# A change to a kernel

A Trainium2 kernel in raw Bass. Each change is traced through the code before it is run; then its result is given, and at the end why.

## The inputs

From the reference program:

~~~python
D_MODEL = 1024
BATCH = 1
SEQ = 256
DEPTH = 1
D_MIX = D_MODEL
MLA_HEADS = 8
MLA_NOPE = 64
MLA_ROPE = 32
MLA_V = 64
MLA_Q_RANK = 384
MLA_KV_RANK = 256
ROPE_BASE = 10000.0
MOBA_HEADS = 8
MOBA_HEAD_DIM = 64
MOBA_BLOCK = 256
MOBA_TOPK = 3
Q_BLOCK = 128
D_FF = 2816
FFN_RES = 0.5
EPS = 1e-6
NEG_INF = -1e30
IN_SPLITS = (MLA_Q_RANK, MLA_KV_RANK, MLA_ROPE,
             MOBA_HEADS * MOBA_HEAD_DIM, MOBA_HEADS * MOBA_HEAD_DIM, MOBA_HEADS * MOBA_HEAD_DIM)
D_IN = sum(IN_SPLITS)
D_CAT = MLA_HEADS * MLA_V + MOBA_HEADS * MOBA_HEAD_DIM
DEPTH_2 = 2
CHUNK = 64
N_MIXERS = 4
NORM_EPS = 1e-6
PLE_DIM = 256
SSD_D_INNER = 2 * D_MODEL
SSD_HEAD_DIM = 64
SSD_HEADS = SSD_D_INNER // SSD_HEAD_DIM
SSD_GROUPS = 4
SSD_HEADS_PER_GROUP = SSD_HEADS // SSD_GROUPS
SSD_STATE = 128
SSD_CONV = 4
SSD_CONV_DIM = SSD_D_INNER + 2 * SSD_GROUPS * SSD_STATE
SSD_IN_DIM = SSD_D_INNER + SSD_CONV_DIM + SSD_HEADS
RET_HEADS = 4
RET_QK_DIM = D_MODEL // RET_HEADS
DIFF_HEADS = 8
def setup_inputs(seed=0):
    out = dict(first_inputs(seed))
    for name, value in second_inputs(seed + 1).items():
        if name != "x":
            out[name + "_2"] = value
    return out
def setup_inputs(seed=0):
    import zlib
    import numpy as np
    out = dict(_drawn_inputs(seed))
    spreads = {}
    factors = {'ffn1_norm': 4.05,
     'mix_norm': 4.4,
     'mla_q_norm': 8.0,
     'mla_kv_norm': 8.0,
     'ffn2_norm': 5.013,
     'ffn_norm_2': 5.385,
     'ple_norm_2': 5.606,
     'ret_norm_2': 3.23}
    for name, (base, spread) in spreads.items():
        noise = np.random.default_rng([zlib.crc32(name.encode()), seed]).standard_normal(out[name].shape)
        drawn = base * np.exp(spread * noise) if base else spread * noise
        out[name] = __import__('jax').numpy.asarray(drawn.astype(out[name].dtype))
    for name, factor in factors.items():
        out[name] = (out[name] * factor).astype(out[name].dtype)
    return out
~~~

## The kernel

This version passes the check below. Parts that the changes do not touch are left out, as marked.

~~~python
from contextlib import ExitStack
import numpy as np
import concourse.bass as bass
from concourse import mybir
ALU = mybir.AluOpType
ACT = mybir.ActivationFunctionType
AX_X = mybir.AxisListType.X
F32 = mybir.dt.float32
F32R = mybir.dt.float32r
I32 = mybir.dt.int32
U32 = mybir.dt.uint32
P = 128
S = 256
NT = S // P
D = 1024
KD = D // P
# ... lines 17 to 19 left out
BANK = 512
FF = 2816
PAIRS = FF // (2 * P)
UNIT = 2048
RING = 4
HIGHS = 3
# ... lines 26 to 29 left out
LATENT = Q_RANK + KV_RANK + ROPE
# ... lines 31 to 41 left out
GROUP = DI // SSD_GROUPS
# ... lines 43 to 45 left out
for head in range(SSD_HEADS):
    if step < SSD_GROUPS * KD and head - 1 not in Z_DONE_AT:
        Z_STEP_OF_HEAD[head] = step
        step += 1
        if step % KD == 0:
            Z_DONE_AT[head] = step // KD - 1
assert step == SSD_GROUPS * KD
# ... lines 53 to 60 left out
EARLY_ROWS = 8
HEAD_AT = {3: 4, 4: 20, 5: 36, 6: 52, 7: 68}
HEAD_SLOTS = KD
PROJ_AT, PROJ_SLOTS = 92, 8
PAIRS_APART = 5
C_ID, C_TRI, C_STRI = 0, 128, 256
C_MASK = 384
C_MASKT = C_MASK + TRI
C_INV = C_MASKT + TRI
C_IOTA = C_INV + HALF
C_EPS = C_IOTA + TOPK
C_END = C_EPS + 1
R_DECAY = 0
R_COS = R_DECAY + RET_HEADS * TRI
R_SIN = R_COS + S
R_END = R_SIN + S
V_QN, V_KVN, V_DTB, V_ALOG, V_SKIP, V_END = 0, 384, 640, 672, 704, 736
(N_FFN1, N_MIX, N_FFN2, N_FINAL1, N_SSD, N_PEER0, N_PLE0, N_RET, N_PEER1, N_PLE1, N_FINAL) = range(11)
T_OF = {n: i for i, n in enumerate((N_FFN1, N_MIX, N_FFN2, N_SSD, N_PEER0, N_PLE0, N_RET, N_PEER1, N_PLE1))}
ROW_OF = {n: i for i, n in enumerate((N_FINAL1, N_PEER0, N_PEER1, N_FINAL))}
(E_FFN1, E_MIX, E_FFN2, E_SSD, E_RET) = range(5)
BUSY_BEFORE = {N_FFN1: 0, N_MIX: 3, N_FFN2: 3, N_SSD: 10, N_PEER0: 0, N_PEER1: 0}
WHOLE_NO = {n: i for i, n in enumerate(BUSY_BEFORE)}
TURN_BANK = 4
TILE_NO = {(n, t): NT * i + t for i, n in enumerate((N_PLE0, N_RET, N_PLE1)) for t in range(NT)}
TILE_BANKS = {N_PLE0: ((0, 1), (2, 3)), N_RET: ((4, 6), (5, 7)), N_PLE1: ((0, 1), (2, 3))}
HALF_KD = KD // 2
ADD_AT = PEER_HEADS * TOPK + 3
SQUARE_AT, SCALE_AT, TURN_AT, HIGH_AT = ADD_AT + 4, ADD_AT + 8, ADD_AT + 11, ADD_AT + 12
LOW_AT = HIGH_AT + HALF_KD
H_OF = {N_MIX: 1, N_FFN2: 2, N_FINAL1: 3, N_PEER0: 4, N_PLE0: 5, N_RET: 6, N_PEER1: 7, N_PLE1: 8, N_FINAL: 9}
U_FFN = 3 * PAIRS
U_MIX = 3 + 4 + 2 + 2 + 1 + 4
U_SSD = 1 + CONV_PAIRS + 8 + 8
U_PEER = 1 + 8
U_PLE = 4 + 1
U_RET = 8 + 8 + 8 + 8
A_FFN1 = 0
A_MIX = A_FFN1 + U_FFN
A_FFN2 = A_MIX + U_MIX
A_SSD = A_FFN2 + U_FFN
A_PEER0 = A_SSD + U_SSD
# ... lines 103 to 109 left out
SPLIT_NO = {u: i for i, u in enumerate(SPLIT_UNITS)}
# ... lines 111 to 138 left out
def build(nc, x, pos_row, pos_col, consts_d, ret_consts_d, vecs_d, gains_d, gain_cols_d, wide_d, units_d, conv_d, pt_d, uv0, uv1, out):
    with ExitStack() as ctx:
        def sb(name, shape, dt=F32):
            return ctx.enter_context(nc.sbuf_tensor(name, shape, dt))
        def sem(name):
            return ctx.enter_context(nc.semaphore(name))
# ... lines 145 to 151 left out
        xT = (sb("xT_hi", [P, KD, S], F32R),
              sb("xT_lo", [P, KD, S], F32R))
        lw, w_lo = twins("lw", [P, RING, UNIT])
        w_hi = sb("w_hi", [P, HIGHS, UNIT], F32R)
        gain = sb("gain", [P, 2, D])
        gain_col = sb("gain_col", [P, len(T_OF), KD])
        warm = sb("warm", [P, N_FINAL + 3])
# ... lines 159 to 193 left out
        def parts(offsets, name, *dims):
            return [region(offsets, f"{name}_{part}", *dims, place=arena_rounded) for part in ("hi", "lo")]
# ... lines 196 to 297 left out
        sel_i = sb("sel_i", [P, 2, TOPK])
        neg_top = sb("neg_top", [P, 1])
        exps = sb("exps", [P, TOPK])
        exp_sum = sb("exp_sum", [P, 1])
        exp_inv = sb("exp_inv", [P, 1])
        expert = [sb(f"expert{i}", [P, TOPK], U32) for i in range(2)]
        weight = [sb(f"weight{i}", [P, TOPK]) for i in range(2)]
        hid = [sb(f"hid{i}", [P, TOPK]) for i in range(2)]
        act_h = [sb(f"act_h{i}", [P, TOPK]) for i in range(2)]
        x_loaded = [sem(f"x_loaded{i}") for i in range(NT)]
        gain_col_loaded = sem("gain_col_loaded")
        consts_loaded = sem("consts_loaded")
        vecs_loaded = sem("vecs_loaded")
        pos_loaded = sem("pos_loaded")
        conv_loaded = sem("conv_loaded")
        pt_loaded = sem("pt_loaded")
        gain_loaded = [sem(f"gain_loaded{i}") for i in range(2)]
# ... lines 315 to 320 stand in the diff
        stored = sem("stored")
        dve_order = sem("dve_order")
        act_order = sem("act_order")
        h_ready = sem("h_ready")
        squared = sem("squared")
        root_ready = sem("root_ready")
        normed = sem("normed")
        turned = sem("turned")
        tile_turned = sem("tile_turned")
        tile_act = sem("tile_act")
        tile_dve = sem("tile_dve")
        first_tile = sem("first_tile")
        gate_first = sem("gate_first")
        xT_act = sem("xT_act")
        xT_dve = sem("xT_dve")
        silu_done = sem("silu_done")
        h_product = sem("h_product")
# ... lines 338 to 432 left out
        pT_low = sem("pT_low")
        def seg_of(i):
            return bank[i // 2 % 2][:, i % 2 * S:(i % 2 + 1) * S]
        block = ctx.enter_context(nc.Block())
        def wait_h(eng, n, t):
            if n == N_FFN1:
                eng.wait_ge(x_loaded[t], 16)
            elif n == N_SSD:
                eng.wait_ge(normed, 2 * N_FINAL1 + t + 1)
            else:
                eng.wait_ge(h_ready, 2 * (H_OF[n] - 1) + t + 1)
        def wait_gain(eng, n):
            eng.wait_ge(gain_loaded[ROW_OF[n] % 2], 16 * (ROW_OF[n] // 2 + 1))
        @block.sync
        def _(sp):
            def load_unit(u, slot, stored=0):
                sp.dma_start(lw[:, slot, :], units_d[u + stored]).then_inc(lw_loaded[slot], 16)
# ... lines 450 to 455 stand in the diff
                with sp.Fori(0, turns) as i:
                    for u in range(first, first + RING):
                        sp.wait_ge(lw_used, RING * i + (u - RING + 1))
                        load_unit(RING * i + u, u % RING, stored)
                for u in range(first + turns * RING, end):
                    sp.wait_ge(lw_used, u - RING + 1)
                    load_unit(u, u % RING, stored)
            loaded = RING
            for layer, first in enumerate((A_PLE0 + 1, A_PLE1 + 1)):
                if layer == 1:
                    load_units(loaded, A_RET)
                    load_units(A_RET, A_RET + 8, 8)
                    load_units(A_RET + 8, A_RET + 16, -8)
                    loaded = A_RET + 16
                load_units(loaded, first)
                sp.wait_ge(row_landed[SLOTS - 2], 16 * (layer + 1) * (ROWS * TOPK // SLOTS))
                loaded = first
            load_units(loaded, UNITS)
            for t in range(NT):
                sp.wait_ge(normed, 2 * N_FINAL + t + 1)
                sp.dma_start(out[t * P:(t + 1) * P], xn[:, t, :]).then_inc(stored, 16)
            sp.wait_ge(stored, NT * 16)
# ... lines 478 to 521 left out
            for j in range(1, peeled + 1):
                body(j, 0)
            with eng.Fori(0, (PAIRS - 1) // 4) as i:
                for e in range(4):
                    body(peeled + 1 + e, i)
        @block.scalar
        def _(act):
            n_act = [0]
            def link(ins):
                n_act[0] += 1
                ins.then_inc(act_order, 1)
                act.wait_ge(act_order, n_act[0])
            def copy(o, i):
                return nc.scalar.activation(o, i, ACT.Copy)
            units_split = [0]
            def high_part(u, i=0):
                no = SPLIT_NO[u]
# ... lines 539 to 544 stand in the diff
                    if u not in WHOLE:
                        high_part(u)
                units_split[0] = max(units_split[0], min(last, UNITS))
            def multiplied(n, ahead=AHEAD):
                split(n + ahead)
                act.wait_ge(lw_used, n)
            def load_gain(n):
                act.dma_start(gain[:, ROW_OF[n] % 2, :], gains_d[ROW_OF[n]].partition_broadcast(P)).then_inc(gain_loaded[ROW_OF[n] % 2], 16)
            def square_root_table(i):
# ... lines 554 to 559 stand in the diff
                for t in range(NT):
                    wait_h(act, n, t)
                    nc.scalar.activation(xn[:, t, :], h[:, t, :], ACT.Square, accum_out=ss[:, t:t + 1]).then_inc(squared, 1)
                    act.wait_ge(squared, NT * n + t + 1)
                    nc.scalar.activation(rt[:, t:t + 1], ss[:, t:t + 1], ACT.Sqrt, bias=eps, scale=1.0 / D).then_inc(root_ready, 1)
                split(ahead)
                if n == N_FFN1:
                    act.wait_ge(gain_col_loaded, 16)
                if n in T_OF:
                    for b in range(4):
                        act.wait_ge(turned, 4 * WHOLE_NO[n] + b + 1)
                        for e in range(2):
                            k = 2 * b + e
                            ins = nc.scalar.activation(xT[0][:, k, :], bank[TURN_BANK + b][:, e * S:(e + 1) * S], ACT.Identity,
                                                       scale=gain_col[:, T_OF[n], k:k + 1])
                        ins.then_inc(xT_act, 1)
            def sigmoid_table(i):
                nc.scalar.activation(warm[:, i:i + 1], ident[:, 0:1], ACT.Sigmoid)
            def root_tile(n, t):
# ... lines 579 to 581 left out
                nc.scalar.activation(rt[:, t:t + 1], ss[:, t:t + 1], ACT.Sqrt, bias=eps, scale=1.0 / D).then_inc(root_ready, 1)
            def high_tile(n, t, ks=range(KD)):
                for k in ks:
                    half, at = k // HALF_KD, k % HALF_KD
                    if at == 0:
                        act.wait_ge(tile_turned, 2 * TILE_NO[n, t] + half + 1)
                    ins = nc.scalar.activation(xT[0][:, k, t * P:(t + 1) * P], bank[TILE_BANKS[n][t][half]][:, at * P:(at + 1) * P],
# ... lines 589 to 591 left out
            def ffn(f):
                first = (A_FFN1, A_FFN2)[f]
                def silu(j, i=0):
                    act.wait_ge(lw_used, i * 12 + (first + (3 * j + 1 if j else 2)))
                    for ft in range(2):
                        nc.scalar.activation(sg[:, j % 2, ft, :], bank[2 * (j % 2) + ft][:, 0:S], ACT.Silu).then_inc(silu_done, 1)
# ... lines 598 to 614 left out
            def attention():
                multiplied(A_MIX + 3)
                copy(u1[:, 0, 0:LATENT // 2], bank[0][:, 0:LATENT // 2])
                copy(u1[:, 0, LATENT // 2:], bank[1][:, 0:LATENT // 2]).then_inc(latent_act, 1)
                for i in range(0, 4, 2):
                    multiplied(A_MIX + 3 + i + 1)
                    copy(mqkT[:, 2 * i:2 * i + 2, :], bank[4 + i][:, :].rearrange("p (k s) -> p k s", s=S)).then_inc(mqk_act, 1)
# ... lines 622 to 631 left out
                nc.scalar.activation(lrt[:, :, :], lms[:, :, :], ACT.Sqrt).then_inc(lat_root, 1)
                multiplied(A_MIX + 9)
                for t in range(NT):
                    copy(mv[:, t, :], bank[t][:, :]).then_inc(mv_act, 1)
                for i, n in enumerate((2, 2, 1)):
                    act.wait_ge(cT_done, i + 1)
                    copy(cT[0][:, 2 * i:2 * i + n, :], bank[2 + i][:, 0:n * S].rearrange("p (k s) -> p k s", s=S)).then_inc(cT_act, 1)
                multiplied(A_MIX + 11)
                for t in range(NT):
                    for c in range(2):
                        copy(q[:, t, 4 * c:4 * c + 4, :], bank[(5, 6, 7, 2)[2 * t + c]][:, 0:4 * QK].rearrange("p (h c) -> p h c", c=QK)).then_inc(q_act, 1)
                multiplied(A_MIX + 12)
                for t in range(NT):
                    for c in range(2):
                        src = bank[(0, 1, 3, 4)[2 * t + c]][:, :].rearrange("p (h c) -> p h c", c=NOPE + VD)
                        copy(kf[:, t, 4 * c:4 * c + 4, 0:NOPE], src[:, :, 0:NOPE]).then_inc(kv_act, 1)
                        copy(vv[:, t, 4 * c:4 * c + 4, :], src[:, :, NOPE:]).then_inc(kv_act, 1)
                for i in range(0, 8, 2):
                    act.wait_ge(qkT_done, i + 1)
                    dst = (qT, kT)[i // 4]
                    copy(dst[0:QK, 2 * (i % 4):2 * (i % 4) + 2, :], bank[i][0:QK, :].rearrange("p (h s) -> p h s", s=S)).then_inc(qkT_act, 1)
# ... lines 653 to 661 left out
                def probT_copy(g):
# ... lines 663 to 665 left out
                    copy(probT[:, g % SOFT_RING, :], bank[2 + g % 2][:, 0:TRI]).then_inc(pT_ready, 1)
# ... lines 667 to 672 left out
                for b in range(4):
                    act.wait_ge(catT_done, b + 1)
                    copy(xT[0][:, 2 * b:2 * b + 2, :], bank[b][:, :].rearrange("p (k s) -> p k s", s=S)).then_inc(catT_act, 1)
                split(A_FFN2 + AHEAD)
            def group_root(m, g):
                act.wait_ge(grp_mean, 4 * m + g + 1)
                nc.scalar.activation(grt[:, :, g:g + 1], gms[:, :, g:g + 1], ACT.Sqrt).then_inc(grp_root, 1)
            def group_turn(m):
                dst = (yT, roT)[m]
                for i in range(8):
                    act.wait_ge(yT_done, 8 * m + i + 1)
                    copy(dst[0][:, 2 * i:2 * i + 2, :], bank[TURN_BANKS[m][i]][:, :].rearrange("p (k s) -> p k s", s=S)).then_inc(yT_act, 1)
# ... lines 685 to 687 left out
            def ssd():
# ... lines 689 to 691 left out
                copy(dt_turned[0:SSD_HEADS, :], bank[6][0:SSD_HEADS, 0:S]).then_inc(dt_moved, 1)
# ... lines 693 to 715 left out
                def xs_copy(i):
                    act.wait_ge(xs_done, i + 1)
                    copy(xs[:, :, 2 * P * i:2 * P * (i + 1)], bank[4 + i % 2][:, :].rearrange("p (t n) -> p t n", t=NT)).then_inc(xs_ready, 1)
# ... lines 719 to 728 left out
                for g in range(SSD_GROUPS):
                    act.wait_ge(cb_done, g + 1)
                    copy(cb[:, g, :], bank[2 + g][:, 0:TRI]).then_inc(cb_ready, 1)
# ... lines 732 to 738 left out
                def gate(c):
                    act.wait_ge(lw_used, A_SSD + 1 + CONV_PAIRS + 2 * (c + 1))
                    for t in range(NT):
                        copy(z[:, t, c * BANK:(c + 1) * BANK], bank[6 + t][:, :]).then_inc(z_ready, 1)
                def silu(c):
                    act.wait_ge(z_ready, NT * (c + 1))
                    for t in range(NT):
                        part = z[:, t, c * BANK:(c + 1) * BANK]
                        nc.scalar.activation(part, part, ACT.Silu).then_inc(z_gated, 1)
# ... lines 748 to 774 left out
            def retention():
                for c in range(4):
                    multiplied(A_RET + 2 * (c + 1))
                    copy(rv[:, 0, c * BANK:(c + 1) * BANK], bank[4 + 2 * (c % 2)][:, :]).then_inc(rv_act, 1)
# ... lines 779 to 801 left out
            def peer_keys(layer):
# ... lines 803 to 805 left out
                copy(wide[:, :], lw[:, first % RING, :]).then_inc(lw_used, 1)
                act.dma_start(pt_whole, pt_d[:, layer]).then_inc(pt_loaded, 16)
            def peer(layer):
                first = (A_PEER0, A_PEER1)[layer]
                def queries(i):
# ... lines 811 to 813 left out
                    copy(pqT[:, i % 2], bank[4 + i % 2][:, :].rearrange("p (k s) -> p k s", s=S)).then_inc(pq_act, 1)
                def scores(i):
                    act.wait_ge(score_done, 8 * layer + i + 1)
                    src = bank[6 + i % 2][:, :].rearrange("p (t k) -> p t k", t=NT)
                    for t in ((slice(0, NT),) if i < 7 else (slice(0, 1), slice(1, 2))):
                        dst = score[:, 0:ROWS, :].rearrange("p (t r) k -> p t r k", t=NT)[:, t, i, :]
                        copy(dst, src[:, t, :]).then_inc(score_act, 1)
# ... lines 821 to 830 left out
                def beside(slot):
# ... lines 832 to 838 left out
                    if slot == PROJ_AT - 8:
                        split((A_PLE0, A_PLE1)[layer] + 1)
                        act.wait_ge(pt_loaded, 16 * (layer + 1))
                        copy(pT[0], pt_whole).then_inc(pT_high, 1)
                    if slot == SQUARE_AT:
                        root_tile((N_PLE0, N_PLE1)[layer], 0)
                    if HIGH_AT <= slot < HIGH_AT + KD:
# ... lines 846 to 856 left out
            def ple(layer):
# ... lines 858 to 884 left out
                if layer == 0:
                    high_tile(N_RET, 0, range(HALF_KD))
                    split(A_RET + 2)
                    high_tile(N_RET, 0, range(HALF_KD, KD))
# ... lines 889 to 896 left out
            norm(N_FFN1, A_FFN1 + 1)
# ... lines 898 to 902 left out
            load_gain(N_PEER0)
            ffn(0)
            norm(N_MIX)
            attention()
            norm(N_FFN2)
            ffn(1)
            norm(N_FINAL1)
            norm(N_SSD)
            load_gain(N_PEER1)
            ssd()
            norm(N_PEER0)
            peer_keys(0)
            peer(0)
            load_gain(N_FINAL)
            ple(0)
            retention()
            norm(N_PEER1)
            peer_keys(1)
            peer(1)
            ple(1)
        @block.vector
        def _(dve):
            n_dve = [0]
            V = nc.vector
            def link(ins):
                n_dve[0] += 1
                ins.then_inc(dve_order, 1)
                dve.wait_ge(dve_order, n_dve[0])
            units_split = [0]
            def low_part(u, i=0):
                no = SPLIT_NO[u]
                dve.wait_ge(hi_ready, i * 12 + (no + 1))
                V.tensor_tensor(w_lo[:, u % RING, :], lw[:, u % RING, :], w_hi[:, no % HIGHS, :].bitcast(F32),
                                ALU.subtract).then_inc(lo_ready, 1)
            def split(last):
                for u in range(units_split[0], min(last, UNITS)):
                    if u not in WHOLE:
                        low_part(u)
                units_split[0] = max(units_split[0], min(last, UNITS))
            def multiplied(n):
                split(n + AHEAD)
                dve.wait_ge(lw_used, n)
            def low_of(parts, ks, src):
                return V.tensor_tensor(parts[1][:, ks, :], src.rearrange("p (k s) -> p k s", s=S), parts[0][:, ks, :].bitcast(F32),
                                       ALU.subtract)
            def norm(n, ahead=0):
                for t in range(NT):
                    dve.wait_ge(root_ready, NT * n + t + 1)
                    link(V.reciprocal(rs[:, t:t + 1], rt[:, t:t + 1]))
                    if n in T_OF:
                        V.tensor_scalar(xn[:, t, :], h[:, t, :], rs[:, t:t + 1], None, ALU.mult).then_inc(normed, 1)
                    else:
                        dst = h if n == N_FINAL1 else xn
                        if t == 0:
                            wait_gain(dve, n)
                        V.scalar_tensor_tensor(dst[:, t, :], h[:, t, :], rs[:, t:t + 1], gain[:, ROW_OF[n] % 2, :],
                                               ALU.mult, ALU.mult).then_inc(normed, 1)
                split(ahead)
                if n in T_OF:
                    if n == N_FFN1:
                        dve.wait_ge(gain_col_loaded, 16)
                    for b in range(4):
                        dve.wait_ge(xT_act, 4 * WHOLE_NO[n] + b + 1)
                        for e in range(2):
                            k = 2 * b + e
                            ins = V.scalar_tensor_tensor(xT[1][:, k, :], bank[TURN_BANK + b][:, e * S:(e + 1) * S], gain_col[:, T_OF[n], k:k + 1],
                                                         xT[0][:, k, :].bitcast(F32), ALU.mult, ALU.subtract)
                        ins.then_inc(xT_dve, 1)
            def scale_tile(n, t):
                dve.wait_ge(root_ready, NT * n + t + 1)
                link(V.reciprocal(rs[:, t:t + 1], rt[:, t:t + 1]))
                if n == N_FINAL:
                    if t == 0:
                        wait_gain(dve, n)
                    V.scalar_tensor_tensor(xn[:, t, :], h[:, t, :], rs[:, t:t + 1], gain[:, ROW_OF[n] % 2, :],
                                           ALU.mult, ALU.mult).then_inc(normed, 1)
                else:
                    V.tensor_scalar(xn[:, t, :], h[:, t, :], rs[:, t:t + 1], None, ALU.mult).then_inc(normed, 1)
            def low_tile(n, t, ks=range(KD)):
                for k in ks:
                    half, at = k // HALF_KD, k % HALF_KD
                    if at == 0:
                        dve.wait_ge(tile_act, 2 * TILE_NO[n, t] + half + 1)
                    ins = V.scalar_tensor_tensor(xT[1][:, k, t * P:(t + 1) * P], bank[TILE_BANKS[n][t][half]][:, at * P:(at + 1) * P],
                                                 gain_col[:, T_OF[n], k:k + 1], xT[0][:, k, t * P:(t + 1) * P].bitcast(F32),
                                                 ALU.mult, ALU.subtract)
# ... lines 989 to 993 left out
            def add_to_h(sources, scale=None, last=True):
                for i, (b, t, c) in enumerate(sources):
                    part = h[:, t, c:c + BANK]
                    if scale is None:
                        ins = V.tensor_tensor(part, bank[b][:, :], part, ALU.add)
                    else:
                        ins = V.scalar_tensor_tensor(part, bank[b][:, :], scale, part, ALU.mult, ALU.add)
# ... lines 1001 to 1008 left out
            def ffn(f):
                first = (A_FFN1, A_FFN2)[f]
                def hidden(j, i=0):
                    pairs = PAIRS * f + j
                    for ft in range(2):
                        dve.wait_ge(silu_done, i * 8 + (2 * pairs + ft + 1))
                        if ft == 0 and pairs:
                            dve.wait_ge(hT_ready, i * 4 + pairs)
                        V.tensor_tensor(h_full[:, ft, :], sg[:, j % 2, ft, :], bank[2 * (j % 2) + ft][:, S:2 * S],
# ... lines 1018 to 1021 left out
                    V.tensor_tensor(hT[1][:, j % 2], h_full[:, :, :], hT[0][:, j % 2].bitcast(F32), ALU.subtract).then_inc(hT_ready, 1)
# ... lines 1023 to 1036 left out
            def positions():
# ... lines 1038 to 1045 left out
                for t, a, n in spans:
                    link(V.tensor_scalar(far[:, a:a + n], pos_hi[:, 0:n], pos_hi[:, S + t:S + t + 1], 65536.0, ALU.subtract, ALU.mult))
                    link(V.scalar_tensor_tensor(dist[:, a:a + n], pos_lo[:, 0:n], pos_lo[:, S + t:S + t + 1], far[:, a:a + n],
                                                ALU.subtract, ALU.add))
# ... lines 1050 to 1055 left out
                for part in parts + (float(2 * np.pi - sum(parts)),):
                    link(V.scalar_tensor_tensor(ang[:, :, :], turns[:, :, :], -part, ang[:, :, :], ALU.mult, ALU.add))
# ... lines 1058 to 1061 left out
            def rope(x1, x2, shape):
# ... lines 1063 to 1073 left out
                V.tensor_tensor(x1, tmp[0], tmp[1], ALU.subtract)
                return V.tensor_tensor(x2, tmp[2], tmp[3], ALU.add)
            def attention():
# ... lines 1077 to 1093 left out
                for i, n in enumerate((2, 2, 1)):
                    dve.wait_ge(cT_act, i + 1)
                    low_of(cT, slice(2 * i, 2 * i + n), bank[2 + i][:, 0:n * S]).then_inc(cT_dve, 1)
# ... lines 1097 to 1108 left out
                def normalise(m):
                    heads = slice(m * HEADS, (m + 1) * HEADS)
# ... lines 1111 to 1138 left out
                for b in range(4):
                    dve.wait_ge(catT_act, b + 1)
                    low_of(xT, slice(2 * b, 2 * b + 2), bank[b][:, :]).then_inc(catT_dve, 1)
# ... lines 1142 to 1148 left out
            def group_norm(m, g, src, gate):
# ... lines 1150 to 1153 left out
                for t in range(NT):
                    part = src[:, t, g * GROUP:(g + 1) * GROUP]
                    ins = V.scalar_tensor_tensor(part, part, grs[:, t, g:g + 1], wide[:, g * GROUP:(g + 1) * GROUP], ALU.mult, ALU.mult)
                    if gate is not None:
                        link(ins)
                        ins = V.tensor_tensor(part, part, gate[:, t, g * GROUP:(g + 1) * GROUP], ALU.mult)
                    ins.then_inc(grp_ready, 1)
            def group_out(m, src, gate=None):
                dst = (yT, roT)[m]
                def low(g):
                    for i in (2 * g, 2 * g + 1):
                        dve.wait_ge(yT_act, 8 * m + i + 1)
                        low_of(dst, slice(2 * i, 2 * i + 2), bank[TURN_BANKS[m][i]][:, :]).then_inc(yT_dve, 1)
# ... lines 1167 to 1180 left out
            def ssd():
# ... lines 1182 to 1191 left out
                link(V.scalar_tensor_tensor(rest, one, -1.0, e, ALU.add, ALU.subtract))
# ... lines 1193 to 1195 left out
                link(V.tensor_tensor(rest, log, rest, ALU.subtract))
                link(V.scalar_tensor_tensor(dt, raw, 0.0, rest, ALU.max, ALU.add))
                V.scalar_tensor_tensor(a, dt, -1.0, ssd_a[:, :].unsqueeze(1).to_broadcast([P, NT, SSD_HEADS]), ALU.mult, ALU.mult).then_inc(a_ready, 1)
                def cums():
# ... lines 1200 to 1202 left out
                    both, low = slice(0, 2 * SSD_HEADS), slice(SSD_HEADS, 2 * SSD_HEADS)
                    link(V.tensor_copy(cumT[both], bank[7][both, P:P + S]))
                    V.tensor_tensor(cumT[low], bank[7][low, P:P + S], cumT[low].bitcast(F32), ALU.subtract).then_inc(cum_ready, 1)
# ... lines 1206 to 1234 left out
                def carry(g):
                    part = slice(g * GROUP, (g + 1) * GROUP)
                    heads = slice(g * HEADS_OF_GROUP, (g + 1) * HEADS_OF_GROUP)
                    dve.wait_ge(carry_done, g + 1)
                    dve.wait_ge(skip_ready, NT)
                    link(V.tensor_tensor(by_head(carried[:, part]), by_head(bank[2 + g][:, :]),
                                         from_start[:, heads].unsqueeze(2).to_broadcast([P, HEADS_OF_GROUP, SSD_P]), ALU.mult))
                    V.tensor_tensor(y[:, 1, part], y[:, 1, part], carried[:, part], ALU.add).then_inc(carry_added, 1)
                def gate_y(g, tiles=range(NT)):
# ... lines 1244 to 1247 left out
                    for t in tiles:
                        part = y[:, t, g * GROUP:(g + 1) * GROUP]
                        link(V.tensor_tensor(part, bank[2 + 2 * (g % 2) + t][:, :], part, ALU.add))
                        V.tensor_tensor(part, part, z[:, t, g * GROUP:(g + 1) * GROUP], ALU.mult).then_inc(y_gated, 1)
# ... lines 1252 to 1272 left out
            def retention():
# ... lines 1274 to 1277 left out
                for i in range(8):
# ... lines 1279 to 1284 left out
                    V.tensor_tensor(dst[:, 2 * (i % 4), :], by_cos[:, 0, :], by_sin[:, 1, :], ALU.subtract)
# ... lines 1286 to 1304 left out
            def peer(layer):
# ... lines 1306 to 1312 left out
                def sums(of, n):
                    half = n // EARLY_ROWS
                    shape = [P, half, n, EARLY_ROWS]
                    return V.tensor_tensor(of[:, 0:n * n].rearrange("p (c a b) -> p c a b", c=half, a=n),
                                           top_v[:, 0, 0:n].unsqueeze(1).unsqueeze(3).to_broadcast(shape),
                                           top_v[:, 1, 0:n].rearrange("p (c b) -> p c b", c=half).unsqueeze(2).to_broadcast(shape), ALU.add)
# ... lines 1319 to 1321 left out
                def first_pick():
                    flat = [cand[:, i].rearrange("p a b -> p (a b)") for i in range(2)]
                    whole, early, late = slice(0, TOPK), slice(0, EARLY_ROWS), slice(EARLY_ROWS, TOPK)
# ... lines 1325 to 1434 left out
                row_gain((N_PEER0, N_PEER1)[layer], 0)
                weigh(0, 0)
                def beside(slot):
# ... lines 1438 to 1442 left out
                    if slot == PROJ_AT - 5:
                        dve.wait_ge(pT_high, layer + 1)
                        V.tensor_tensor(pT[1], pt_whole, pT[0].bitcast(F32), ALU.subtract).then_inc(pT_low, 1)
                    if slot == PROJ_AT + PROJ_SLOTS + 4:
                        row_gain((N_PEER0, N_PEER1)[layer], 1)
# ... lines 1448 to 1451 left out
                    if LOW_AT <= slot < LOW_AT + KD:
# ... lines 1453 to 1456 left out
                def two_rows(first, i, slots):
                    tile = first // PEER_HEADS
                    for par in range(2):
                        row = first + par
                        ahead = pick(i * 2 + (row + 1), 1 - par)
# ... lines 1462 to 1464 left out
                        for k in range(TOPK):
# ... lines 1466 to 1471 left out
                            n = next(ahead, None)
                            if k >= 1:
# ... lines 1474 to 1476 left out
                                n = next(ahead, None)
# ... lines 1478 to 1484 left out
            def ple(layer):
                n, first = (N_PLE0, N_PLE1)[layer], (A_PLE0, A_PLE1)[layer] + 1
                def gated(c, t):
                    part = slice(c * BANK, (c + 1) * BANK)
                    dve.wait_ge(pg_ready, 4 * layer + 2 * c + t + 1)
                    link(V.tensor_tensor(ple_mul[:, t, part], bank[4 + 2 * c + t][:, :], ple_gate[:, t, part], ALU.mult))
                    ins = V.tensor_tensor(h[:, t, part], h[:, t, part], ple_mul[:, t, part], ALU.add)
                    if c == 1:
                        ins.then_inc(h_ready, 1)
                split(first + 1)
                scale_tile(n, 1)
                split(first + 2)
                low_tile(n, 1)
                split(first + 3)
                gated(0, 0)
                split(first + 4)
                gated(0, 1)
                gated(1, 0)
                split(A_RET + 1 if layer == 0 else UNITS)
                scale_tile((N_RET, N_FINAL)[layer], 0)
                gated(1, 1)
                if layer == 0:
                    low_tile(N_RET, 0, range(HALF_KD))
                    split(A_RET + 2)
                    low_tile(N_RET, 0, range(HALF_KD, KD))
                    scale_tile(N_RET, 1)
                    low_tile(N_RET, 1)
                else:
                    scale_tile(N_FINAL, 1)
            norm(N_FFN1, A_FFN1 + 1)
            ffn(0)
            norm(N_MIX)
            attention()
            norm(N_FFN2)
            ffn(1)
            norm(N_FINAL1)
            norm(N_SSD)
            ssd()
            norm(N_PEER0)
            peer(0)
            ple(0)
            retention()
            norm(N_PEER1)
            peer(1)
            ple(1)
        @block.tensor
        def _(pe):
            unit = [0]
            def mm(o, lhsT, rhs, start, stop, **more):
                return nc.tensor.matmul(o, lhsT, rhs, start=start, stop=stop, **more)
            arriving = [None]
            def next_unit(u=None, i=0):
                if u is None:
                    while unit[0] in WHOLE:
                        unit[0] += 1
                    u = unit[0]
                    unit[0] += 1
                no = SPLIT_NO[u]
                pe.wait_ge(lo_ready, i * 12 + (no + 1))
                return w_hi[:, no % HIGHS, :], w_lo[:, u % RING, :]
            def product(o, lhsT, rhs, start, stop, **more):
                mm(o, lhsT[0], rhs[0], start, False, **more)
                mm(o, lhsT[0], rhs[1], False, False, **more)
                return mm(o, lhsT[1], rhs[0], False, stop, **more)
            def arrived(k):
                if arriving[0] and k % 2 == 0:
                    pe.wait_ge(arriving[0][0], arriving[0][1] + k // 2 + 1)
            def both(parts, *at):
                return [a[at] for a in parts]
            def stay_busy(b, products):
                for _ in range(products):
                    mm(bank[b][:, 0:S], zeros, consts[:, 0:S], True, True)
            def norm(n):
                stay_busy(2 if n in (N_PEER0, N_PEER1) else 0, BUSY_BEFORE[n])
                for t in range(NT):
                    pe.wait_ge(normed, 2 * n + t + 1)
                    for b in range(4):
                        for k in range(2):
                            ins = nc.tensor.transpose(bank[TURN_BANK + b][:, k * S + t * P:k * S + (t + 1) * P],
                                                      xn[:, t, (2 * b + k) * P:(2 * b + k + 1) * P], ident)
                        if t == 1:
                            ins.then_inc(turned, 1)
                arriving[0] = (xT_dve, 4 * WHOLE_NO[n])
            def turn_tile(n, t):
                pe.wait_ge(normed, NT * n + t + 1)
                for half in range(2):
                    for at in range(HALF_KD):
                        k = half * HALF_KD + at
                        ins = nc.tensor.transpose(bank[TILE_BANKS[n][t][half]][:, at * P:(at + 1) * P], xn[:, t, k * P:(k + 1) * P], ident)
                    ins.then_inc(tile_turned, 1)
            ALL = slice(None)
            def turned_pair(*pair, **more):
                for _ in turned_steps(*pair, **more):
                    pass
            def turned_steps(outs, src, u=None, i=0, units_left=None):
                w = [a.rearrange("p (k n) -> p k n", k=KD) for a in next_unit(u, i)]
                for e in range(2):
                    if e == 1 and units_left is not None:
                        pe.wait_ge(lw_used, units_left)
                    for k in range(KD):
                        if e == 0:
                            arrived(k)
                        ins = product(outs[e], both(w, ALL, k, slice(e * P, (e + 1) * P)), both(src, ALL, k, ALL), k == 0, k == KD - 1)
                        if (e, k) == (1, KD - 1):
# ... lines 1589 to 1596 left out
            def row_steps(outs, src, kts, width, by_tile=False):
                K, at_k = sum(kts), 0
                for n in kts:
                    w = [a[:, 0:n * width].rearrange("p (k n) -> p k n", n=width) for a in next_unit()]
                    if by_tile and at_k + n == K:
                        for o, t, a, b in outs:
                            for k in range(n):
                                if t == 0:
                                    arrived(at_k + k)
                                ins = product(o, both(src, ALL, at_k + k, slice(t * P, (t + 1) * P)), both(w, ALL, k, slice(a, b)),
# ... lines 1607 to 1610 left out
                    for k in range(n):
                        arrived(at_k + k)
                        for o, t, a, b in outs:
                            ins = product(o, both(src, ALL, at_k + k, slice(t * P, (t + 1) * P)), both(w, ALL, k, slice(a, b)),
# ... lines 1615 to 1620 left out
            def rows_by_tile(n, outs, first_done, turn_at=None):
                w = []
                for t in range(NT):
                    for k in range(KD):
                        half, at = k // HALF_KD, k % HALF_KD
                        if (t, k) == (0, turn_at):
                            turn_tile(n, 1)
                        if at == 0:
                            pe.wait_ge(tile_dve, 2 * TILE_NO[n, t] + half + 1)
                            if t == 0:
                                w.append([a.rearrange("p (k n) -> p k n", n=BANK) for a in next_unit()])
                        ins = product(outs[t], both(xT, ALL, k, slice(t * P, (t + 1) * P)), both(w[half], ALL, at, ALL), k == 0, k == KD - 1)
                        if t == 0 and k == KD - 1 and first_done:
                            ins.then_inc(first_done, 1)
                        if t == 1 and at == HALF_KD - 1:
                            ins.then_inc(lw_used, 1)
            def ffn(f):
                first = (A_FFN1, A_FFN2)[f]
                def gate_up(u, j, i=0):
                    for g in range(2):
                        w = [a.rearrange("p (k n) -> p k n", k=KD) for a in next_unit(u + g, i)]
                        for ft in range(2):
                            for k in range(KD):
                                if ft == 0:
                                    arrived(k)
                                ins = product(bank[2 * (j % 2) + ft][:, g * S:(g + 1) * S], both(w, ALL, k, slice(ft * P, (ft + 1) * P)),
                                              both(xT, ALL, k, ALL), k == 0, k == KD - 1)
                        arriving[0] = None
                        ins.then_inc(lw_used, 1)
                def down(u, j, i=0):
                    w = [a.rearrange("p (e n) -> p e n", e=2) for a in next_unit(u, i)]
                    pe.wait_ge(hT_ready, i * 4 + (PAIRS * f + j + 1))
                    for t, ft in ([(t, ft) for ft in range(2) for t in range(NT)] if j < PAIRS - 1 else
                                  [(t, ft) for t in range(NT) for ft in range(2)]):
                        for c in range(2):
                            ins = product(bank[4 + 2 * t + c][:, :], both(hT, ALL, j % 2, ft, slice(t * P, (t + 1) * P)),
                                          both(w, ALL, ft, slice(c * BANK, (c + 1) * BANK)), j == 0 and ft == 0, True, skip_group_check=True)
                        if j == PAIRS - 1 and (t, ft) == (0, 1):
                            ins.then_inc(first_tile, 1)
                    ins.then_inc(lw_used, 1)
                def body(j, i):
                    u = first + 3 * j - 1
                    gate_up(u, j, i)
                    down(u + 2, j - 1, i)
# ... lines 1665 to 1668 left out
            def attention():
                half = LATENT // 2
                rows([(bank[2 * t + c][:, 0:half], t, c * half, (c + 1) * half) for t in range(NT) for c in range(2)],
# ... lines 1672 to 1688 left out
                rows([(bank[(5, 6, 7, 2)[2 * t + c]][:, 0:4 * QK], t, c * 4 * QK, (c + 1) * 4 * QK) for t in range(NT) for c in range(2)],
                     both(cT, ALL, slice(0, 3)), (2, 1), HEADS * QK)
                pe.wait_ge(mv_act, 2)
                rows([(bank[(0, 1, 3, 4)[2 * t + c]][:, :], t, c * BANK, (c + 1) * BANK) for t in range(NT) for c in range(2)],
                     both(cT, ALL, slice(3, 5)), (2,), D)
# ... lines 1694 to 1747 left out
            def group_out(m, src, srcT):
# ... lines 1749 to 1758 left out
                if m == 0:
                    pe.wait_ge(e_ready, SSD_HEADS)
                    stay_busy(0, 8)
# ... lines 1762 to 1774 left out
            def ssd():
                def steps():
                    w = [a[:, 0:KD * SSD_HEADS].rearrange("p (k n) -> p k n", k=KD) for a in next_unit()]
                    for k in range(KD):
                        ins = product(bank[6][0:SSD_HEADS, 0:S], both(w, ALL, k, ALL), both(xT, ALL, k, ALL), k == 0, k == KD - 1)
# ... lines 1780 to 1785 left out
                def cums():
# ... lines 1787 to 1791 left out
                    for t in range(NT):
                        for copy in range(2):
                            ins = mm(bank[7][copy * SSD_HEADS:(copy + 1) * SSD_HEADS, (t + 1) * P:(t + 2) * P], a[:, t, :], tri, True, True)
# ... lines 1795 to 1865 left out
            def retention():
                turn_tile(N_RET, 0)
                for c in range(4):
# ... lines 1869 to 1872 left out
                    if c == 0:
                        rows_by_tile(N_RET, out, None, turn_at=KD - 2)
# ... lines 1875 to 1916 left out
            def peer(layer):
# ... lines 1918 to 1929 left out
                def projection():
# ... lines 1931 to 1933 left out
                    for c in range(2):
                        for t in range(NT):
                            for k in range(2):
                                ins = product(bank[4 + 2 * c + t][:, :], both(pT, ALL, k, slice(t * P, (t + 1) * P)),
                                              both(w, ALL, k, slice(c * BANK, (c + 1) * BANK)), k == 0, k == 1)
# ... lines 1939 to 1969 left out
            def ple(n):
                pe.wait_ge(tile_dve, 2 * TILE_NO[n, 0] + 2)
                stay_busy(0, 6)
# ... lines 1973 to 1975 left out
            norm(N_FFN1)
            ffn(0)
            norm(N_MIX)
            attention()
            norm(N_FFN2)
            ffn(1)
            norm(N_SSD)
            ssd()
            peer_start(N_PEER0)
            norm(N_PEER0)
# ... lines 1986 to 1988 left out
            peer_start(N_PEER1)
            norm(N_PEER1)
            peer(1)
            ple(N_PLE1)
def blocks(w, first, last, step, kts):
    k_tiles = np.asarray(w).reshape(-1, P, w.shape[-1])
    for a in range(first, last, step):
        k = 0
        for n in kts:
            part = k_tiles[k:k + n, :, a:a + step].transpose(1, 0, 2).reshape(P, -1)
            yield np.pad(part, ((0, 0), (0, UNIT - part.shape[1])))
            k += n
def kernel(**inputs):
# ... lines 2002 to 2007 left out
    def peer_units(layer):
        units.append(v["peer_keys_2"][layer].transpose(3, 0, 1, 2).reshape(P, -1))
        add(v["peer_w_q_2"][layer], 0, 2 * PEER_HEADS * KEYS, 2 * P, (KD,))
# ... lines 2011 to 2013 left out
    def ffn_units(n):
        gate, up, down = (v[f"ffn{n}_w_{g}"][0] for g in ("gate", "up", "down"))
        for j in range(PAIRS + 1):
            if j < PAIRS:
                add(gate[:, 2 * P * j:2 * P * (j + 1)], 0, 2 * P, 2 * P, (KD,))
                add(up[:, 2 * P * j:2 * P * (j + 1)], 0, 2 * P, 2 * P, (KD,))
# ... lines 2020 to 2024 left out
    add(w_in, LATENT, LATENT + 2 * MOBA, 2 * P, (KD,))
# ... lines 2026 to 2030 left out
    add(ssd_in, DI, DI + 2 * P, 2 * P, (KD,))
    add(ssd_in, DI + CONV_DIM, DI + CONV_DIM + SSD_HEADS, SSD_HEADS, (KD,))
    add(ssd_in, DI + 2 * P, DI + CONV_DIM, 2 * P, (KD,))
# ... lines 2034 to 2037 left out
    add(ret_in, 0, 2 * D, 2 * P, (KD,))
# ... lines 2039 to 2045 left out
    arrays = {
# ... lines 2047 to 2053 left out
        "gain_cols": np.stack([v["ffn1_norm"][0], v["mix_norm"][0], v["ffn2_norm"][0], mix[0], ffn[0], ple[0],
                               mix[1], ffn[1], ple[1]]).reshape(-1, KD, P).transpose(2, 0, 1),
# ... lines 2056 to 2069 left out
~~~

## The check

Each version is built for the chip and then run in the instruction-level simulator with its race detector on. The run must end, and the outputs must be finite and agree with the reference within bounds. A version can fail by a data race, a semaphore race, a deadlock, NaN or inf, wrong values, a read of memory that it has not written, or a refusal by the build. The simulator fills memory that was never written with NaN and refuses most reads of bytes that still belong to an earlier tile.

## Change 1, to the kernel above

~~~diff
--- before.py
+++ after.py
@@ -315,6 +315,9 @@
         wide_loaded = sem("wide_loaded")
         lw_loaded = [sem(f"lw_loaded{i}") for i in range(RING)]
         lw_used = sem("lw_used")
+        warm_set = sem("warm_set")
+        first_hi = sem("first_hi")
+        first_lo = sem("first_lo")
         hi_ready = sem("hi_ready")
         lo_ready = sem("lo_ready")
         ret_loaded = sem("ret_loaded")
@@ -450,6 +453,8 @@
             for t in range(NT):
                 sp.dma_start(h[:, t, :], x[t * P:(t + 1) * P]).then_inc(x_loaded[t], 16)
             for u in range(RING):
+                if u == 1:
+                    sp.wait_ge(x_loaded[NT - 1], 16)
                 load_unit(u, u)
             def load_units(first, end, stored=0):
                 turns = (end - first) // RING
@@ -539,6 +544,11 @@
                 act.wait_ge(lw_loaded[u % RING], i * (12 // RING * 16) + 16 * (u // RING + 1))
                 if no >= HIGHS:
                     act.wait_ge(lw_used, i * 12 + (SPLIT_UNITS[no - HIGHS] + 1))
+                if u == A_FFN1 and i == 0:
+                    half = UNIT // 2
+                    copy(w_hi[:, 0, 0:half], lw[:, 0, 0:half]).then_inc(first_hi, 1)
+                    copy(w_hi[:, 0, half:], lw[:, 0, half:]).then_inc(hi_ready, 1)
+                    return
                 copy(w_hi[:, no % HIGHS, :], lw[:, u % RING, :]).then_inc(hi_ready, 1)
             def split(last):
                 for u in range(units_split[0], min(last, UNITS)):
@@ -554,6 +564,8 @@
                 nc.scalar.activation(warm[:, i:i + 1], ident[:, 0:1], ACT.Sqrt)
             def norm(n, ahead=0):
                 if n == N_FFN1:
+                    act.wait_ge(warm_set, 1)
+                    nc.scalar.activation(warm[:, 0:1], warm[:, 1:2], ACT.Sqrt)
                     act.wait_ge(consts_loaded, 16)
                 else:
                     square_root_table(n)
~~~

### Trace

1. The diff, hunk by hunk.
 - Hunk 1 declares three semaphores: `warm_set`, `first_hi`, `first_lo`.
 - Hunk 2, on the sync queue, adds `sp.wait_ge(x_loaded[NT - 1], 16)` before `load_unit(1, 1)`. It touches `x_loaded[1]` and the order of the unit loads into `lw`.
 - Hunk 3, in ScalarE's `high_part`, splits the copy of unit 0 into two copies of 1024 columns. The first increments `first_hi`, the second `hi_ready`.
 - Hunk 4, in ScalarE's `norm`, adds for `N_FFN1` a wait for `warm_set` at 1 and a Sqrt activation from `warm[:, 1:2]` into `warm[:, 0:1]`, ahead of `act.wait_ge(consts_loaded, 16)`.

2. Hunk 2: can the added wait stall the sync queue? The loop above issues `sp.dma_start(h[:, t, :], ...).then_inc(x_loaded[t], 16)` for t = 0 and 1, with no wait in front in the printed lines. For u = 0, `load_unit(0, 0)` is issued. For u = 1 the queue waits until `x_loaded[1]` reaches 16, which that h load alone supplies in full. Only 16 means that all its data landed, as the Trainium skill's page on DMA states, and 16 is the value used. For u = 2 and 3 the loads go out without a further wait. The wait needs nothing from another engine, so it ends. `wait_h` on ScalarE reads the same semaphore at the same value and nothing clears it in the printed code.

3. Hunk 3: is the split copy covered for its readers? With `A_FFN1 = 0` and u = 0, i = 0, the slot is 0 and the pair of copies fills `w_hi[:, 0, 0:1024]` and `w_hi[:, 0, 1024:2048]`. The index 0 in place of `no % HIGHS` requires that `SPLIT_NO[0]` be 0; `SPLIT_UNITS` is left out, but `SPLIT_NO` enumerates it, and unit 0 would be first in ascending order. `hi_ready` still gains exactly 1 for this unit, so later counts `no + 1` keep their values.

4. `low_part(0)` waits for `hi_ready` at 1 and reads all 2048 columns. The increment sits on the second copy only. Does it cover the first? The PSUM page describes the ScalarE queue as strict FIFO, and the increment fires on completion of the second copy, issued behind the first. Whether the race detector takes completion of the later copy as covering the earlier is not stated by the Trainium skill. `first_hi` has an increment and no waiter, which blocks nobody. `first_lo` has neither. This stays a minor open point, and only matters if ScalarE reaches it.

5. Hunk 4: who raises `warm_set`? The wait is `act.wait_ge(warm_set, 1)`. The name is created by hunk 1, so no unchanged line, printed or left out, can refer to it. The other added lines carry `then_inc(first_hi, 1)` and `then_inc(hi_ready, 1)`, and nothing else. The hunk offsets (315 to 315, 450 to 453, 539 to 544, 554 to 564) grow by 3, 2 and 5, exactly the printed additions. The VectorE, TensorE and GpSimd programs receive no edit. The count of increments is zero against a wait for one.

6. Is the wait reached? ScalarE's program calls `norm(N_FFN1, A_FFN1 + 1)` ahead of `ffn(0)`, with n = `N_FFN1` = 0, so the branch is taken at build time and the wait is emitted. ScalarE then stops for good. The value stays at 0, as no instruction touches it.

7. What follows on the other engines? The squares and `root_ready` for `N_FFN1` come after the stop. VectorE's `norm` waits at `dve.wait_ge(root_ready, 1)`, TensorE waits for `normed` at 1, and the sync queue waits in `load_units` for `lw_used`, which TensorE raises. At the end `stored` never reaches its count. Every one of these waits hangs on ScalarE.

8. The Sqrt behind the wait reads `warm[:, 1:2]`. Within the printed lines, `square_root_table(i)` and `sigmoid_table(i)` write columns of `warm`, both on ScalarE; no printed line fills column 1 before this point. That would be a read of unwritten memory, with the simulator's NaN there. The instruction stands behind the wait in the same queue, so it does not start.

9. Weighing. The unmatched wait on `warm_set` is certain on every schedule and comes before the unwritten `warm` column and before the split copy. The forecast is a hang: ScalarE waits for ever, and the other engines wait on it.

Verdict before the run: it deadlocks (chance of passing: 2 in 100).

### Result

The version deadlocked.

~~~text
DeadlockException: Deadlock detected!
simulate(): machine quiescent with 43 timeline(s) still parked — deadlock:
  core 0 I-1117: parked on SemWait { wait: SyncWait { sync_type: semaphore, id: 116, ant_name: Some("warm_set"), wait_mode: sem_ge_imm, wait_value: Some(1), wait_reg: None }, receive_overhead_ns: 8 }
  core 0 I-16396: parked on SemWait { wait: SyncWait { sync_type: semaphore, id: 115, ant_name: Some("lw_used"), wait_mode: sem_ge_reg, wait_value: None, wait_reg: Some("SP_tmp_66") }, receive_overhead_ns: 0 }
  core 0 I-297: parked on SemWait { wait: SyncWait { sync_type: semaphore, id: 128, ant_name: Some("normed"), wait_mode: sem_ge_imm, wait_value: Some(2), wait_reg: None }, receive_overhead_ns: 8 }
  core 0 I-3555: parked on SemWait { wait: SyncWait { sync_type: semaphore, id: 127, ant_name: Some("root_ready"), wait_mode: sem_ge_imm, wait_value: Some(1), wait_reg: None }, receive_overhead_ns: 7 }
  core 0 I-8699: parked on SemWait { wait: SyncWait { sync_type: semaphore, id: 128, ant_name: Some("normed"), wait_mode: sem_ge_imm, wait_value: Some(1), wait_reg: None }, receive_overhead_ns: 29 }
[cut]
~~~

## Trying a fix

Steps 5 and 6 found it: I-1117 is parked on `warm_set` at 1, which nothing raises; `root_ready` and `normed` follow. The repair must supply that increment and, by step 8, fill `warm[:, 1:2]`. One VectorE memset ahead of its `norm` supplies both.

~~~diff
--- before.py
+++ after.py
@@ -937,4 +937,5 @@
             n_dve = [0]
             V = nc.vector
+            V.memset(warm[:, 1:2], 1.0).then_inc(warm_set, 1)
             def link(ins):
                 n_dve[0] += 1
~~~

The memset waits for nothing, so `warm_set` reaches 1 and the Sqrt reads a written column. Column 1 is next written by `square_root_table(N_MIX)` on ScalarE itself, behind that read. The risk uncovered is the split copy: `hi_ready` rises only on its second half, but `xT_act` already covers two activations by the last one's increment in the version that passed. `first_hi` without a waiter should block nothing. Chance of passing: 93 in 100.

The patched version passed the check.

The pass bears out that the missing increment caused the deadlock, and shows that the simulator accepts the Sqrt and both half copies. The memset supplies the increment and the column together, so the pass does not show what the Sqrt would have done with the column unwritten; the patched version was not run on a chip. The patch cures the fault and gives up nothing. `first_hi` still has no waiter, and `low_part` for unit 0 waits for `hi_ready`, which rises on the second half; neither is a fault in correctness. That column 1 is next written at `N_MIX` rests on printed lines, with ScalarE's lines 598 to 614 and 898 to 902 left out.

## Why change 1 failed

A `wait_ge` for a count that its semaphore has not reached ends only if some instruction raises that name to the awaited count, and that instruction must not itself need anything that stands behind the wait. The rule comes from the code and the message. Before the change, ScalarE's first wait in `norm` was for `consts_loaded`, and the Sqrt on `warm` did not exist there. A chip would hang too (not run): the Trainium skill's page on debugging hangs names unsatisfiable semaphore waits as a cause.

The trace in hindsight. The forecast was right. Step 5 decided it, and step 6 showed that the wait is reached. Step 7's waits on `root_ready` at 1, `normed` at 1 and `lw_used` all appear in the message. Step 8's second fault, the read of `warm[:, 1:2]` with no printed writer, did not get to show: the patched version fills that column before it raises `warm_set`. Step 8 rested on printed lines, with many left out. The failing run stopped before any split copy, so it settled nothing about step 4's doubt. The patched version ran the split copies and passed, so the simulator took the second copy's increment as covering the first. Step 3's reading that `SPLIT_NO[0]` is 0 still rests on the left-out `SPLIT_UNITS`, and the pass agrees with it.

To carry over. When a change adds a semaphore and a wait on it, find the increments under that name that bring it to the awaited count, and check that each is reached without first needing anything that stands behind the wait.
